# A change to a kernel

A Trainium2 kernel in Tile. Each change is traced through the code before it is run; then its result is given, and at the end why.

## The inputs

From the reference program:

~~~python
D_MODEL = 1024
BATCH = 1
SEQ = 256
DEPTH = 2
HGRN_WIDTH = D_MODEL // 2
HGRN_HEAD_DIM = 128
HGRN_HEADS = HGRN_WIDTH // HGRN_HEAD_DIM
HGRN_CHUNK = 64
HGRN_PROJ = 4 * HGRN_WIDTH
RWKV_WIDTH = D_MODEL // 2
RWKV_HEAD_DIM = 64
RWKV_HEADS = RWKV_WIDTH // RWKV_HEAD_DIM
RWKV_DECAY_LORA = 64
RWKV_AAA_LORA = 64
RWKV_GATE_LORA = 128
RWKV_LN_EPS = 64e-5
RWKV_PROJ = 3 * RWKV_WIDTH + RWKV_DECAY_LORA + RWKV_AAA_LORA + RWKV_GATE_LORA
AR_PROJ = HGRN_PROJ + RWKV_PROJ
ATTN_HEADS = 8
ATTN_HEAD_DIM = D_MODEL // ATTN_HEADS
MOBA_BLOCK = 256
MOBA_TOPK = 3
MOBA_QCHUNK = 64
ROPE_THETA = 10000.0
D_FF = 4 * D_MODEL
PLE_DIM = 256
N_EVEN = (DEPTH + 1) // 2
N_ODD = DEPTH // 2
NORM_EPS = 1e-6
DEPTH_2 = 1
CHUNK = 64
D_MIX = D_MODEL
C_CONV = D_MIX // 4
CONV_WIDTH = 31
N_HEADS = 8
HEAD_DIM = 64
D_ATT = N_HEADS * HEAD_DIM
D_Q_LAT = 256
D_KV_LAT = 128
IDX_HEADS = 8
IDX_DIM = 64
TOPK_MAX = 256
Q_BLOCK = 128
C_POOL = D_MIX // 4
POOL_WINDOWS = (2, 4, 8, 16)
N_GROUPS = 4
def setup_inputs(seed=0):
    out = dict(first_inputs(seed))
    for name, value in second_inputs(seed + 1).items():
        if name != "x":
            out[name + "_2"] = value
    return out
def setup_inputs(seed=0):
    import zlib
    import numpy as np
    out = dict(_drawn_inputs(seed))
    spreads = {}
    factors = {'hgrn_lb': 3.672,
     'hgrn_onorm': 2.802,
     'rwkv_w2': 8.0,
     'rwkv_a2': 3.958,
     'rwkv_kk': 8.0,
     'rwkv_ka': 2.883,
     'rwkv_ln_w': 3.048,
     'rwkv_ln_b': 6.899,
     'q_norm': 8.0,
     'k_norm': 8.0,
     'norm1_g_2': 8.0,
     'conv_b_2': 8.0,
     'conv_ln_g_2': 8.0,
     'conv_ln_b_2': 8.0,
     'q_norm_g_2': 8.0,
     'kv_norm_g_2': 8.0,
     'w_uq_2': 3.973,
     'w_uk_2': 3.839,
     'pool_scale_2': 7.923,
     'norm2_g_2': 6.173,
     'router_g_b_2': 8.0,
     'router_e_b_2': 8.0}
    for name, (base, spread) in spreads.items():
        noise = np.random.default_rng([zlib.crc32(name.encode()), seed]).standard_normal(out[name].shape)
        drawn = base * np.exp(spread * noise) if base else spread * noise
        out[name] = jnp.asarray(drawn.astype(out[name].dtype))
    for name, factor in factors.items():
        out[name] = (out[name] * factor).astype(out[name].dtype)
    return out
~~~

## The kernel

This version passes the check below. Parts that the changes do not touch are left out, as marked.

~~~python
from contextlib import ExitStack
import numpy as np
import concourse.bass as bass
import concourse.tile as tile
from concourse import mybir
from concourse._compat import with_exitstack
F32 = mybir.dt.float32
F32R = mybir.dt.float32r
U8 = mybir.dt.uint8
BF16 = mybir.dt.bfloat16
I32 = mybir.dt.int32
AF = mybir.ActivationFunctionType
ALU = mybir.AluOpType
AX = mybir.AxisListType
PSUM = bass.MemoryType.PSUM
S = 256
D = 1024
KT = 8
# ... lines 19 to 22 left out
def _layout_cols():
    o = 0
    for name, n in (("attn_norm0", 8), ("attn_norm1", 8), ("mlp_norm0", 8), ("mlp_norm1", 8), ("mu", 14),
                    ("w0", 4), ("a0", 4), ("k_k", 4), ("k_a", 4), ("r_k", 4), ("lb", 12), ("norm1_g", 8),
# ... lines 27 to 33 left out
def tile_body(ctx, tc, a, out, stop=None, dbg=None):
    nc = tc.nc
    V, A, G, T = nc.vector, nc.scalar, nc.gpsimd, nc.tensor
    mult, add, sub, amax = ALU.mult, ALU.add, ALU.subtract, ALU.max
    const = ctx.enter_context(tc.tile_pool(name="const", bufs=1))
    keep = ctx.enter_context(tc.tile_pool(name="keep", bufs=1))
    wpool = []
    wsp = []
    w0 = ctx.enter_context(tc.tile_pool(name="w0", bufs=1))
    pa = ctx.enter_context(tc.tile_pool(name="pa", bufs=4, space=PSUM))
# ... lines 44 to 46 left out
    def psb():
        return ppool[0].tile([128, 512], F32, name="pb")
    def psf():
        return ppool[1].tile([128, 512], F32, name="pf")
    def dump(name, ap):
        if dbg is not None and name in dbg:
            nc.sync.dma_start(dbg[name], ap)
    x = keep.tile([128, 2, D], F32, name="x")
    for tb in range(2):
# ... lines 56 to 67 left out
    def row_bcast(pool, name, src, n):
        t = pool.tile([128, n], F32, name=name)
        nc.scalar.dma_start(t, src.partition_broadcast(128))
        return t
    def slab(src, k, n):
        t = wpool[-1].tile([128, k, n], F32, name="w", tag="w", padded_shape=[128, 2048 // n, n])
        nc.sync.dma_start(t, src.rearrange("(k p) n -> p k n", p=128))
        return t
    def split_tile(src, k, n):
        t = wsp[-1].tile([128, 2, k, n], F32R, name="s", tag="s", padded_shape=[128, 2, 1024 // n, n])
        hi, lo = t[:, 0], t[:, 1]
        A.copy(hi, src)
        V.tensor_tensor(lo, src, hi, sub)
        return hi, lo
    def split_rows(src, k, n):
        t = slab(src, k, n)
# ... lines 84 to 89 left out
    def split_cols(src, n):
        t = slab(src, KT, n)
        return [split_tile(t[:, :, c:c + 128], KT, 128) for c in range(0, n, 128)]
# ... lines 93 to 96 left out
    def split(dst, i, src, scale=None, bias=None):
        if scale is None:
            A.copy(dst[0], src)
            V.tensor_tensor(dst[1], src, dst[0], sub)
        else:
            A.activation(dst[0], src, AF.Copy, scale=scale)
            V.scalar_tensor_tensor(dst[1], src, scale, dst[0], op0=mult, op1=sub)
    def pair(name):
        return (w0.tile([128, KT, S], F32R, name=name + "h"), w0.tile([128, KT, S], F32R, name=name + "l"))
    def rsqrt_small(outap, inap, scale, eps):
        n = inap.shape[-1]
        G.tensor_scalar(outap, inap, scale, eps, op0=mult, op1=add)
        G.tensor_tensor(outap, outap, mhalf[:, :n], ALU.pow)
    def token_rstd(name):
        ss = w0.tile([128, 2], F32, name="ss", bufs=2)
        rs = keep.tile([128, 2], F32, name=name)
        for tb in range(2):
            junk = w0.tile([128, D], BF16, name="junk")
            A.activation(junk, x[:, tb, :], AF.Square, accum_out=ss[:, tb:tb + 1])
        rsqrt_small(rs, ss, 1.0 / D, EPS)
        return rs, ss
    def transpose_tokens(src, dst, kts, evac):
        for k0 in range(0, len(kts), 2):
            p = psb()
            for i, kt in enumerate(kts[k0:k0 + 2]):
                for tb in range(2):
                    T.transpose(p[:, i * 256 + tb * 128:i * 256 + tb * 128 + 128], src(tb, kt), ident)
            for i, kt in enumerate(kts[k0:k0 + 2]):
                evac(kt, p[:, i * 256:(i + 1) * 256])
    def alt(i):
        return A if i % 2 else V
    def scaled(i, dst, src, s):
        if i % 2:
            A.activation(dst, src, AF.Copy, scale=s)
        else:
            V.tensor_scalar(dst, src, s, None, op0=mult)
    def plain(i, dst, src):
        if i % 2:
            A.copy(dst, src)
        else:
            V.tensor_copy(dst, src)
    def x_to_features(gain):
        xT = pair("xT")
        def ev(kt, p):
            split((xT[0][:, kt, :], xT[1][:, kt, :]), kt, p, None if gain is None else gain[:, kt:kt + 1])
        transpose_tokens(lambda tb, kt: x[:, tb, kt * 128:(kt + 1) * 128], xT, list(range(KT)), ev)
# ... lines 143 to 149 left out
    def dense_tok(act, nkt, src, ncol, consume):
        for n0 in range(0, ncol, 1024):
# ... lines 152 to 154 left out
            for k0 in range(0, nkt, ks):
                w = split_rows(src[k0 * 128:(k0 + ks) * 128, n0:n0 + nn], ks, nn)
# ... lines 157 to 169 left out
    def dense_tok1(act, nkt, src, consume):
        acc = [psa(), psa()]
        for k0 in range(0, nkt, 4):
            w = slab(src[k0 * 128:(k0 + 4) * 128, :], 4, 512)
# ... lines 174 to 177 left out
        for tb in range(2):
# ... lines 179 to 182 left out
    def mixer0(aT):
        es = ctx.enter_context(ExitStack())
        wpool.append(es.enter_context(tc.tile_pool(name="wp0", bufs=3)))
        ppool.append(es.enter_context(tc.tile_pool(name="pb0", bufs=4, space=PSUM)))
        R = es.enter_context(tc.tile_pool(name="R0", bufs=1))
        RW = es.enter_context(tc.tile_pool(name="R0w", bufs=2))
        def r4(shape, name):
            return R.tile(shape, F32, name=name, tag="r4", bufs=17)
        def h4(shape, name):
            return R.tile(shape, F32, name=name, tag="h4", bufs=8)
        cst = R.tile([128, 642], F32, name="c0")
        nc.scalar.dma_start(cst, a["c0"])
        maskE, maskL, scan0, hind = (cst[:, 0:256], cst[:, 256:384], cst[:, 384:640], cst[:, 640:642])
        lvl = R.tile([128, 15 * 128], U8, name="lvl")
        lvf = wpool[-1].tile([128, 15 * 128], F32, name="lvf", tag="w")
        nc.scalar.dma_start(lvf, a["lvl"])
        V.tensor_copy(lvl, lvf)
        ones64 = R.tile([128, 128], F32, name="ones64")
# ... lines 201 to 205 left out
        g2w = R.tile([128, 512], F32, name="g2w")
        nc.scalar.dma_start(g2w, a["rwkv_g2"])
        rows = row_bcast(R, "rows0", a["rows0"], 1536)
        onorm, ln_w, ln_b = rows[:, 0:512], rows[:, 512:1024], rows[:, 1024:1536]
        omu = R.tile([128, 14], F32, name="omu")
        V.tensor_scalar(omu, col("mu", 0, 14), -1.0, 1.0, op0=mult, op1=add)
        hw0 = R.tile([128, 8], F32, name="hw0")
        V.tensor_scalar(hw0, col("w0", 0, 8), 0.5, None, op0=mult)
        ka2 = R.tile([128, 8], F32, name="ka2")
        V.tensor_scalar(ka2[:, 0:4], col("k_a", 0, 4), 0.5, None, op0=mult)
        V.tensor_scalar(ka2[:, 4:8], col("k_a", 0, 4), -0.5, 1.0, op0=mult, op1=add)
        rkind = R.tile([128, 4, 2], F32, name="rkind")
# ... lines 218 to 221 left out
        lt = R.tile([128, 4, 8], F32, name="lt")
# ... lines 223 to 228 left out
        rs, _ = token_rstd("rs0")
        xn = [r4([128, D], f"xn{tb}") for tb in range(2)]
        for tb in range(2):
            V.tensor_scalar(xn[tb], x[:, tb, :], rs[:, tb:tb + 1], None, op0=mult)
        hT = w0.tile([128, KT, S], F32, name="hT0", tag="xTh")
        transpose_tokens(lambda tb, kt: xn[tb][:, kt * 128:(kt + 1) * 128], hT, list(range(KT)),
                         lambda kt, p: scaled(kt, hT[:, kt, :], p, col("attn_norm0", kt)))
        def proj(c0, use, ps):
            w = slab(a["w_in_ar"][:, c0:c0 + 256], KT, 256)
            for i in range(2):
                p = ps()[:, 0:256]
                mm_feat(p, w, hT, KT, i * 128)
                use(i, p)
        def shifted(dst, p, t):
            e = RW.tile([128, S + 1], F32, name="ext")
# ... lines 244 to 246 left out
        wa = R.tile([128, S], F32, name="wa")
        gd = R.tile([128, S], F32, name="gd")
# ... lines 249 to 267 left out
        for j2 in range(2):
            sq = RW.tile([128, 2, S], F32, name="sq", tag="t2", bufs=4)
# ... lines 270 to 284 left out
        V.tensor_scalar(ta, ta, 0.5, 0.5, op0=mult, op1=add)
# ... lines 286 to 290 left out
        tot = R.tile([128, 8, 2], F32, name="tot")
# ... lines 292 to 298 left out
        pc = R.tile([128, 4], F32, name="pc")
# ... lines 300 to 305 left out
        for m in range(2):
            for h in range(2):
# ... lines 308 to 312 left out
                bd.append(t)
# ... lines 314 to 316 left out
        rh = r4([128, 4, S], "rh")
        V.tensor_tensor(rh, rx, eL, mult)
        V.tensor_tensor(rx, rx, kp, mult)
        bon = R.tile([128, 2, 8], F32, name="bon")
# ... lines 321 to 327 left out
        for m in range(2):
            f = RW.tile([128, 4, 128], F32, name="bkf", tag="t2", bufs=4)
# ... lines 330 to 341 left out
        for b in range(2):
# ... lines 343 to 354 left out
            for j in range(4):
                js = slice(2 * j, 2 * j + 2)
                for m in range(2):
                    p = psb()
                    for h in range(2):
                        for q, r in enumerate((al, rh)):
# ... lines 361 to 370 left out
        for l in range(1, 7):
            for b in range(2):
                for hh in range(2):
                    hs = slice(4 * hh, 4 * hh + 4)
                    Wm = RW.tile([128, 4, 128], F32, name="Wm", bufs=3)
# ... lines 376 to 408 left out
        Sbd = R.tile([128, 4, 128], F32, name="Sbd")
        G.memset(Sbd[0:64, :, 64:128], 0.0)
        G.memset(Sbd[64:128, :, 0:64], 0.0)
        for b in range(2):
            bs = slice(b * 128, b * 128 + 128)
            X = RW.tile([128, 512], F32, name="X", tag="t2", bufs=4)
            SA = RW.tile([128, 512], F32, name="SA", tag="t2", bufs=4)
# ... lines 416 to 441 left out
            for j in range(4):
                if b:
                    T.matmul(py[:, j * 128:(j + 1) * 128], rh[:, j, bs], Sbd[:, j, :], start=True, stop=False,
# ... lines 445 to 450 left out
            st = RW.tile([128, 8, 4], F32, name="st")
            y = RW.tile([128, 512], F32, name="y", tag="t2", bufs=4)
            y2 = RW.tile([128, 512], F32, name="y2", tag="t2", bufs=4)
# ... lines 454 to 485 left out
        for j2 in range(2):
            def useq(i, p):
                th = RW.tile([128, S], F32, name="th")
                A.activation(th, p, AF.Tanh, scale=0.5)
                V.scalar_tensor_tensor(q[:, 2 * j2 + i, :], th, 1.0, p, op0=add, op1=mult)
# ... lines 491 to 495 left out
        def useg(tb, h, p):
            th = RW.tile([128, 512], F32, name="thg", tag="t2", bufs=4)
            A.activation(th, p, AF.Tanh, scale=0.5)
            V.scalar_tensor_tensor(hg[:, tb, :], th, 1.0, p, op0=add, op1=mult)
            G.tensor_tensor(hg[:, tb, :], hg[:, tb, :], onorm, mult)
        dense_tok1(hT, KT, a["w_in_ar"][:, 1024:1536], usev)
        dense_tok1(hT, KT, a["w_in_ar"][:, 1536:2048], useg)
        ST = h4([128, 2, 4, 128], "ST")
        STx = R.tile([128, 4, 128], F32, name="STx")
# ... lines 505 to 551 left out
        for b in range(2):
# ... lines 553 to 558 left out
            st = RW.tile([128, 4, 2], F32, name="hst")
            o = RW.tile([128, 512], F32, name="ho", tag="t2", bufs=4)
# ... lines 561 to 572 left out
        es.close()
    def ffn(l):
        rs, _ = token_rstd(f"rsf{l}")
        rs2 = keep.tile([128, 2], F32, name=f"rsf2{l}")
        G.tensor_tensor(rs2, rs, rs, mult)
# ... lines 578 to 580 left out
        def up(j):
# ... lines 582 to 585 left out
            mm_feat3(p, wu.pop(j), xT, KT)
            r = work.tile([128, S], F32, name="relu")
            A.activation(r, p, AF.Relu)
            u = work.tile([128, S], F32, name="u")
            uh = work.tile([128, S], F32R, name="uh", bufs=3)
            ul = work.tile([128, S], F32R, name="ul", bufs=3)
            V.scalar_tensor_tensor(u, p, 0.0, r, op0=amax, op1=mult)
            A.copy(uh, u)
            G.tensor_tensor(ul, u, uh, sub)
            us[j] = uh, ul
        def down(j):
            if j % 2 == 0:
                for i, w in enumerate(split_rows(a["w_down"][l][j * 128:(j + 2) * 128, :], 2, 1024)):
                    wd[j + i] = w
            w, (uh, ul) = wd.pop(j), us.pop(j)
            for tb in range(2):
                ts = slice(tb * 128, tb * 128 + 128)
                for h in range(2):
                    hs = slice(h * 512, h * 512 + 512)
                    mm3(acc[tb][h], (uh[:, ts], ul[:, ts]), (w[0][:, hs], w[1][:, hs]), j == 0, j == 31)
        up(0)
        for j in range(32):
            if j < 31:
                up(j + 1)
            down(j)
        for h in range(2):
# ... lines 612 to 622 stand in the diff
        ss = work.tile([128, 2, 2], F32, name="pss")
        rh = keep.tile([128, 2], F32, name=f"rh{l}")
        for tb in range(2):
            for h in range(2):
                p = psb()
                for k in range(2):
                    T.matmul(p, pT[:, k, tb * 128:(tb + 1) * 128], w[:, k, h * 512:(h + 1) * 512],
                             start=(k == 0), stop=(k == 1))
                junk = work.tile([128, 512], BF16, name="junk2")
                A.activation(junk, p, AF.Square, accum_out=ss[:, tb, h:h + 1])
                V.tensor_tensor(pg[:, tb, h * 512:(h + 1) * 512], p, gr[:, h * 512:(h + 1) * 512], mult)
# ... lines 634 to 639 stand in the diff
            A.activation(th, p, AF.Tanh, scale=0.5)
            V.scalar_tensor_tensor(th, th, 1.0, pg[:, tb, h * 512:(h + 1) * 512], op0=add, op1=mult)
            xs = x[:, tb, h * 512:(h + 1) * 512]
            V.scalar_tensor_tensor(xs, th, rh[:, tb:tb + 1], xs, op0=mult, op1=add)
        dense_tok(xT, KT, a["ple_gate"][l], D, gate)
    def attention(oT):
        es = ctx.enter_context(ExitStack())
        R = es.enter_context(tc.tile_pool(name="R1", bufs=1))
        RW = es.enter_context(tc.tile_pool(name="R1w", bufs=3))
        rot = R.tile([128, 2, 2, 64], F32, name="rot")
        nc.scalar.dma_start(rot, a["rot"].rearrange("p (a b f) -> p a b f", a=2, b=2))
        cm = R.tile([128, 128], F32, name="cm")
        nc.scalar.dma_start(cm, a["causal"])
        gains = row_bcast(R, "gains", a["qkn"], 256)
        tab = R.tile([128, 2, 2, 2, 128], F32, name="tab")
        for m in range(2):
            for tb in range(2):
                g1, g2 = gains[:, m * 128:m * 128 + 64], gains[:, m * 128 + 64:m * 128 + 128]
                cos, sin = rot[:, 0, tb, :], rot[:, 1, tb, :]
                G.tensor_tensor(tab[:, m, 0, tb, 0:64], g1, cos, mult)
                G.tensor_tensor(tab[:, m, 0, tb, 64:128], g2, cos, mult)
                V.scalar_tensor_tensor(tab[:, m, 1, tb, 0:64], g2, -1.0, sin, op0=mult, op1=mult)
                G.tensor_tensor(tab[:, m, 1, tb, 64:128], g1, sin, mult)
        rs, ss = token_rstd("rs1")
        epsx = R.tile([128, 2], F32, name="epsx")
        G.tensor_scalar(epsx, ss, EPS / D, EPS * EPS, op0=mult, op1=add)
        xT = x_to_features(col("attn_norm1", 0, 8))
        v = R.tile([128, 2, D], F32, name="v")
        qk = {}
        rr = R.tile([128, 2, 2, 8], F32, name="rr")
        def usev(tb, h, p):
            A.activation(v[:, tb, h * 512:(h + 1) * 512], p, AF.Copy, scale=rs[:, tb:tb + 1])
        def useqk(m, half):
            def use(tb, _, p):
                sq = RW.tile([128, 512], F32, name="sq", bufs=2)
# ... lines 675 to 679 left out
                d = qk[m, tb, half] = R.tile([128, 512], F32, name="qk", bufs=6)
# ... lines 681 to 691 left out
        def head(h):
# ... lines 693 to 698 left out
            t = RW.tile([128, 512], F32, name="qkT")
# ... lines 700 to 704 left out
            e = RW.tile([128, 384], F32, name="e")
            st = RW.tile([128, 12], F32, name="ast")
# ... lines 707 to 717 left out
            V.reciprocal(st[:, 10:12], st[:, 6:8])
            V.tensor_scalar(e[:, 0:128], e[:, 0:128], st[:, 10:11], None, op0=mult)
            V.tensor_scalar(e[:, 128:384], e[:, 128:384], st[:, 11:12], None, op0=mult)
            p = psb()
            for i, o in enumerate((0, 2, 1)):
                T.transpose(p[:, i * 128:(i + 1) * 128], e[:, o * 128:(o + 1) * 128], ident)
            eT = RW.tile([128, 384], F32, name="eT")
            A.copy(eT, p[:, 0:384])
            p = psb()
            T.matmul(p[:, 0:256], v[:, 0, hs], eT[:, 0:256], start=True, stop=True)
            T.matmul(p[:, 128:256], v[:, 1, hs], eT[:, 256:384], start=False, stop=True, skip_group_check=True)
            split((oT[0][:, h, :], oT[1][:, h, :]), h, p[:, 0:256])
        dense_tok(xT, KT, a["w_qkv"][:, 2048:3072], 1024, usev)
        for half in range(2):
            for m in range(2):
                o = m * 1024 + half * 512
                dense_tok(xT, KT, a["w_qkv"][:, o:o + 512], 512, useqk(m, half))
            for h in range(4):
                head(4 * half + h)
        es.close()
    def modulation(R):
        th = R.tile([128, 8], F32, name="cth")
        cond = R.tile([128, 8, 32], F32, name="cond")
        A.activation(th, col("c", 0, 8), AF.Tanh, scale=0.5)
        V.scalar_tensor_tensor(th, th, 1.0, col("c", 0, 8), op0=add, op1=mult)
        V.tensor_scalar(cond, th[:, :, None].to_broadcast([128, 8, 32]), 0.5, None, op0=mult)
# ... lines 744 to 768 stand in the diff
        return mc.rearrange("p g (s h) i -> p (g s) (h i)", s=2), gates, part
    def second(R, mcf, gates, yT):
# ... lines 771 to 776 stand in the diff
        nc.scalar.dma_start(smallw, a["smallw"])
        w_uq = smallw[:, 0:1024].rearrange("p (k n) -> p k n", k=2)
        w_uk, w_uv = smallw[:, 1024:1536], smallw[:, 1536:2048]
        pool_w = smallw[:, 2048:2304].rearrange("p (i n) -> p i n", i=2)
        c2 = R2.tile([128, 128 + 512], F32, name="c2")
        nc.scalar.dma_start(c2, a["c2"])
# ... lines 783 to 805 stand in the diff
        G.memset(kib[0:64, 1, :], 0.0)
        def use0(i, p):
            if i == 0:
                A.copy(ck, p)
            else:
                V.tensor_copy(kib[0:64, 0, :], p[0:64, :])
                V.tensor_copy(kib[64:128, 1, :], p[64:128, :])
        proj(0, use0)
        qi = R2.tile([128, 4, S], F32, name="qi")
        for j2 in range(2):
            proj(256 + 256 * j2, lambda i, p: plain(i, qi[:, 2 * j2 + i, :], p))
        wf8 = R2.tile([8, S], F32, name="wf8")
        proj(1792, lambda i, p: V.tensor_scalar(wf8, p[0:8, :], 512.0 ** -0.5, None, op0=mult), 1)
        p = psb()
        for tb in range(2):
            T.transpose(p[:, tb * 8:tb * 8 + 8], wf8[:, tb * 128:(tb + 1) * 128], ident[0:8, 0:8])
        wit = R2.tile([128, 2, 8], F32, name="wit")
        V.tensor_copy(wit, p[:, 0:16].rearrange("p (b h) -> p b h", b=2))
        sel = []
        for b in range(2):
            nk = 128 * (b + 1)
            sc = R2.tile([128, nk], F32, name=f"sc{b}")
            for j in range(4):
                p = psb()
                p2 = p[:, 0:2 * nk].rearrange("p (h k) -> p h k", h=2)
                T.matmul(p2, qi[:, j, b * 128:(b + 1) * 128], kib[:, :, 0:nk], start=True, stop=True)
                rel = RW.tile([128, 2, 256], F32, name="rel")
# ... lines 833 to 840 left out
            for r in range(8):
                m8 = RW.tile([128, 8], F32, name="m8")
# ... lines 843 to 845 left out
            sel.append(sc)
        cg = t2([128, 2, S], "cg")
        csq = t2([128, 2, S], "csq")
# ... lines 849 to 852 left out
        rq = R2.tile([128, 2], F32, name="rq")
        p = psb()
        for tb in range(2):
# ... lines 856 to 860 left out
        qT = R2.tile([128, 4, S], F32, name="qT")
# ... lines 862 to 866 left out
        for tb in range(2):
            T.transpose(p[:, tb * 128:(tb + 1) * 128], ck[:, tb * 128:(tb + 1) * 128], ident)
        ks = R2.tile([128, 4], F32, name="ks")
        for tb in range(2):
            junk = RW.tile([128, 128], BF16, name="kj")
            A.activation(junk, p[:, tb * 128:(tb + 1) * 128], AF.Square, accum_out=ks[:, tb:tb + 1])
        rsqrt_small(ks[:, 2:4], ks[:, 0:2], 1.0 / 128, EPS)
        kn = R2.tile([128, 2, 128], F32, name="kn")
        for tb in range(2):
            V.scalar_tensor_tensor(kn[:, tb, :], p[:, tb * 128:(tb + 1) * 128], ks[:, 2 + tb:3 + tb], kvg, op0=mult, op1=mult)
        p = psb()
        for tb in range(2):
            T.transpose(p[:, tb * 128:(tb + 1) * 128], kn[:, tb, :], ident)
        ckT = R2.tile([128, S], F32, name="ckT")
        A.copy(ckT, p[:, 0:256])
        kbd = []
        for j in range(4):
            t = t2([128, 2, S], f"kbd{j}")
            kbd.append(t)
# ... lines 886 to 891 left out
        vv = R2.tile([128, 2, 512], F32, name="vv")
# ... lines 893 to 896 left out
        for j in range(4):
            e = RW.tile([128, 2, 384], F32, name="de")
            for b in range(2):
# ... lines 900 to 904 left out
                st = RW.tile([128, 8], F32, name="dst")
# ... lines 906 to 915 left out
            for i in range(2):
# ... lines 917 to 919 left out
                eT = RW.tile([128, 384], F32, name="deT")
# ... lines 921 to 927 left out
        u = R2.tile([128, 2, 30 + S], F32, name="u")
        G.memset(u[:, :, 0:30], 0.0)
        av = t2([128, 2, S], "av")
        proj(1024, lambda i, p: A.copy(av[:, i, :], p))
        def useg(i, p):
            th = RW.tile([128, S], F32, name="cgt")
            A.activation(th, p, AF.Tanh, scale=0.5)
            V.scalar_tensor_tensor(u[:, i, 30:], th, 1.0, av[:, i, :], op0=add, op1=mult)
        proj(1280, useg)
        ckh = R2.tile([128, 2, 31], F32, name="ckh")
        V.tensor_scalar(ckh, col("conv_k", 0, 62).rearrange("p (i w) -> p i w", i=2), 0.5, None, op0=mult)
        cv = t2([128, 2, S], "cv")
# ... lines 940 to 945 left out
        hln = R2.tile([128, 4], F32, name="hln")
# ... lines 947 to 949 left out
        for tb in range(2):
            for i in range(2):
                T.transpose(p[:, tb * 256 + i * 128:tb * 256 + (i + 1) * 128], cv[:, i, tb * 128:(tb + 1) * 128], ident)
        ct = t2([128, 2, 256], "ct")
        bs_ = R2.tile([128, 2, 6], F32, name="bns")
        mv = R2.tile([128, 2, 4], F32, name="mv")
        for tb in range(2):
# ... lines 957 to 960 left out
        for tb in range(2):
# ... lines 962 to 966 left out
        for i in range(2):
            yh = RW.tile([128, S], F32, name="yh")
            th = RW.tile([128, S], F32, name="cgt")
            V.tensor_scalar(yh, p[:, i * 256:(i + 1) * 256], hln[:, i:i + 1], hln[:, 2 + i:3 + i], op0=mult, op1=add)
            A.activation(th, yh, AF.Tanh)
            V.scalar_tensor_tensor(yh, th, 1.0, yh, op0=add, op1=mult)
            split((yT[0][:, i, :], yT[1][:, i, :]), i, yh)
        pe = R2.tile([128, 2, 16 + S], F32, name="pe")
        s2 = R2.tile([128, 2, 16 + S], F32, name="s2")
        s4 = R2.tile([128, 2, 16 + S], F32, name="s4")
        G.memset(pe[:, :, 0:16], 0.0)
        proj(1536, lambda i, p: plain(i, pe[:, i, 16:], p))
        G.memset(s2[:, :, 0:16], 0.0)
        G.memset(s4[:, :, 0:16], 0.0)
        G.tensor_tensor(s2[:, :, 1:], pe[:, :, 1:], pe[:, :, 0:15 + S], add)
        G.tensor_tensor(s4[:, :, 2:], s2[:, :, 2:], s2[:, :, 0:14 + S], add)
        G.tensor_tensor(s2[:, 1, 4:], s4[:, 1, 4:], s4[:, 1, 0:12 + S], add)
        G.tensor_copy(s2[64:128, 0, :], s4[64:128, 0, :])
        G.tensor_copy(s4[64:128, 1, :], s2[64:128, 1, :])
        G.tensor_tensor(s2[64:128, 1, 8:], s4[64:128, 1, 8:], s4[64:128, 1, 0:8 + S], add)
        pm = t2([128, 2, S], "pm")
        G.tensor_tensor(pm, s2[:, :, 16:], pinv, mult)
        G.tensor_tensor(pm, pm, pe[:, :, 16:], sub)
        for i in range(2):
            p = psb()
# ... lines 992 to 998 stand in the diff
        return es, mixres
    def moe(R, mcf, gates):
        es = ctx.enter_context(ExitStack())
        R3 = es.enter_context(tc.tile_pool(name="R3", bufs=1))
        RW = es.enter_context(tc.tile_pool(name="R3w", bufs=2))
        gs = R3.tile([128, 8], F32, name="gs3")
        V.scalar_tensor_tensor(gs, mcf[:, 4, :], 1.0, col("norm2_g", 0, 8), op0=add, op1=mult)
        sh = mcf[:, 3, :]
        c3 = R3.tile([128, 36 + 128 + 128 + 32 + 32], F32, name="c3")
        nc.scalar.dma_start(c3, a["c3"])
        iota, tri, base32, gbase = c3[:, 0:128], c3[:, 128:256], c3[:, 256:288], c3[:, 288:320]
        rb = row_bcast(R3, "rb", a["router_b"], 36)
        rw = R3.tile([128, 8, 36], F32, name="rw")
        nc.scalar.dma_start(rw, a["router_w"].rearrange("(k p) n -> p k n", p=128))
        rs, _ = token_rstd("rs3")
        xn = R3.tile([128, 2, D], F32, name="xn3")
        for tb in range(2):
            V.tensor_scalar(xn[:, tb, :], x[:, tb, :], rs[:, tb:tb + 1], None, op0=mult)
        hT = w0.tile([128, KT, S], F32, name="hT3", tag="xTh")
        def affine(i, dst, p, kt):
            if i % 2:
                A.activation(dst, p, AF.Identity, scale=gs[:, kt:kt + 1], bias=sh[:, kt:kt + 1])
            else:
                V.tensor_scalar(dst, p, gs[:, kt:kt + 1], sh[:, kt:kt + 1], op0=mult, op1=add)
        transpose_tokens(lambda tb, kt: xn[:, tb, kt * 128:(kt + 1) * 128], hT, list(range(KT)),
                         lambda kt, p: affine(kt, hT[:, kt, :], p, kt))
        lg = R3.tile([128, 2, 36], F32, name="lg")
        p = psb()
        for tb in range(2):
            for k in range(KT):
                T.matmul(p[:, tb * 36:tb * 36 + 36], hT[:, k, tb * 128:(tb + 1) * 128], rw[:, k, :],
                         start=(k == 0), stop=(k == KT - 1))
        V.tensor_tensor(lg, p[:, 0:72].rearrange("p (b n) -> p b n", b=2), rb[:, None, :].to_broadcast([128, 2, 36]), add)
        dump("lg", lg)
        s1 = R3.tile([128, 2, 8], F32, name="s1")
        t4 = R3.tile([128, 2, 4], F32, name="t4")
        go = R3.tile([128, 2, 4], F32, name="go")
        el = R3.tile([128, 2, 8], F32, name="el")
        t32 = R3.tile([128, 2, 32], F32, name="t32")
        oh = R3.tile([128, 2, 2, 8], F32, name="oh")
        cs = R3.tile([128, 2, 8], F32, name="cs")
        OH = R3.tile([128, 2, 2, 32], F32, name="OH")
        M = R3.tile([128, 2, 32], F32, name="M")
        bc = lambda ap, n: ap.to_broadcast([128, 2, n])
        def first_max(dst, src, mx, n):
            V.tensor_reduce(mx, src, AX.X, amax)
            V.tensor_tensor(dst, src, bc(mx, n), ALU.is_equal)
# ... lines 1046 to 1061 left out
        gt = R3.tile([128, 2, 2], F32, name="gt3")
# ... lines 1063 to 1072 left out
        T.matmul(p[:, 32:64], tri, M[:, 1, :], start=True, stop=False)
        T.matmul(p[:, 32:64], ones, M[:, 0, :], start=False, stop=True)
        T.matmul(p[:, 64:96], ones, M[:, 0, :], start=True, stop=False)
        T.matmul(p[:, 64:96], ones, M[:, 1, :], start=False, stop=True)
        rk = R3.tile([128, 3, 32], F32, name="rk")
        V.tensor_copy(rk, p[:, 0:96].rearrange("p (b n) -> p b n", b=3))
        over = R3.tile([128, 2, 32], F32, name="over")
        slot = R3.tile([128, 2, 2], F32, name="slot")
        V.tensor_tensor(t32, rk[:, 0:2, :], base32[:, None, :].to_broadcast([128, 2, 32]), add)
        for r in range(1, 8):
            V.tensor_scalar(over, rk[:, 0:2, :], 32.0 * r, 992.0, op0=ALU.is_ge, op1=mult)
            V.tensor_tensor(t32, t32, over, add)
        for k in range(2):
            V.tensor_tensor(over, t32, OH[:, :, k, :], mult)
            V.tensor_reduce(slot[:, :, k:k + 1], over, AX.X, add)
        dump("slot", slot)
        dump("gt", gt)
        cmax = R3.tile([128, 9], F32, name="cmax")
        cint = R3.tile([128, 1], I32, name="cint")
        V.tensor_reduce(cmax[:, 0:1], rk[:, 2, :], AX.X, amax)
        for r in range(1, 8):
            V.tensor_scalar(cmax[:, r:r + 1], cmax[:, 0:1], 32.0 * r, None, op0=ALU.is_gt)
        V.tensor_reduce(cmax[:, 8:9], cmax[:, 1:8], AX.X, add)
        V.tensor_copy(cint, cmax[:, 8:9])
        more = R3.tile([128, 4], F32, name="more")
        V.tensor_scalar(more, slot.rearrange("p b k -> p (b k)"), -1024.0, None, op0=add)
# ... lines 1099 to 1104 stand in the diff
            o2 = RW.tile([128, 2, 128], F32, name="o2")
            for tb in range(2):
                c0, c1 = sl[:, 2 * tb:2 * tb + 1], sl[:, 2 * tb + 1:2 * tb + 2]
                V.tensor_scalar(oo[:, tb, :], iota, c0, None, op0=ALU.is_equal)
                V.scalar_tensor_tensor(oo[:, tb, :], iota, c1, oo[:, tb, :], op0=ALU.is_equal, op1=add)
                V.tensor_scalar(og[:, tb, :], iota, c0, gt[:, tb, 0:1], op0=ALU.is_equal, op1=mult)
                V.tensor_scalar(o2[:, tb, :], iota, c1, gt[:, tb, 1:2], op0=ALU.is_equal, op1=mult)
                V.tensor_tensor(og[:, tb, :], og[:, tb, :], o2[:, tb, :], add)
            xg = RW.tile([128, 8, 128], F32, name="xg")
            for k0 in range(0, 8, 4):
                p = psb()
                for i in range(4):
                    for tb in range(2):
                        T.matmul(p[:, i * 128:(i + 1) * 128], xn[:, tb, (k0 + i) * 128:(k0 + i + 1) * 128], oo[:, tb, :],
                                 start=(tb == 0), stop=(tb == 1))
                for i in range(4):
                    affine(i, xg[:, k0 + i, :], p[:, i * 128:(i + 1) * 128], k0 + i)
            hp = []
# ... lines 1123 to 1130 stand in the diff
                hp.append(p)
            th = RW.tile([128, 512], F32, name="mth")
            A.activation(th, hp[0], AF.Tanh, scale=0.5)
            V.scalar_tensor_tensor(th, th, 1.0, hp[0], op0=add, op1=mult)
            V.scalar_tensor_tensor(th, th, 0.5, hp[1], op0=mult, op1=mult)
            p = psb()
            for i in range(4):
                T.transpose(p[:, i * 128:(i + 1) * 128], th[:, i * 128:(i + 1) * 128], ident)
            ht = RW.tile([128, 4, 128], F32, name="ht")
            A.copy(ht, p.rearrange("p (i s) -> p i s", i=4))
            p = psb()
            for tb in range(2):
                T.transpose(p[:, tb * 128:(tb + 1) * 128], og[:, tb, :], ident)
            ogT = RW.tile([128, 256], F32, name="ogT")
            A.copy(ogT, p[:, 0:256])
# ... lines 1146 to 1153 stand in the diff
                y = RW.tile([128, 512], F32, name="y3")
                A.copy(y, p)
                for tb in range(2):
                    T.matmul(acc[tb][h], ogT[:, tb * 128:(tb + 1) * 128], y, start=first, stop=last)
# ... lines 1158 to 1167 stand in the diff
            group(sg[:, g, :], a["exp_w1"][es4], a["exp_w3"][es4], a["exp_w2"][es4], acc, g == 0, g == 7)
        add_moe(acc)
        rounds = nc.values_load(cint[0:1, 0:1], min_val=0, max_val=7)
        with tc.If(rounds > 0):
            with tc.For_i(0, rounds, 1):
                with tc.For_i(0, 32, 4) as e0:
                    acc = [[psa() for h in range(2)] for tb in range(2)]
                    es4 = bass.ds(e0, 4)
# ... lines 1176 to 1230 stand in the diff
    def fcol(v):
        return np.ascontiguousarray(v.reshape(-1, 128).T)
    mu = g["rwkv_mu"][0]
    parts = {
        "attn_norm0": fcol(g["attn_norm"][0]), "attn_norm1": fcol(g["attn_norm"][1]),
        "mlp_norm0": fcol(g["mlp_norm"][0]), "mlp_norm1": fcol(g["mlp_norm"][1]),
        "mu": fcol(np.concatenate([mu[1536:1792], mu[512:1024], mu[0:512], mu[1024:1536]])),
        "w0": fcol(g["rwkv_w0"][0]), "a0": fcol(g["rwkv_a0"][0]), "k_k": fcol(g["rwkv_kk"][0]),
        "k_a": fcol(g["rwkv_ka"][0]), "r_k": fcol(g["rwkv_rk"][0]),
        "lb": np.ascontiguousarray(g["hgrn_lb"].reshape(3, 4, 128).transpose(2, 1, 0)).reshape(128, 12),
        "norm1_g": fcol(g["norm1_g_2"][0]), "norm2_g": fcol(g["norm2_g_2"][0]), "cq_g": fcol(g["q_norm_g_2"][0]),
        "conv_k": np.ascontiguousarray(g["conv_k_2"][0].reshape(31, 2, 128).transpose(2, 1, 0)).reshape(128, 62),
        "conv_b": fcol(g["conv_b_2"][0]), "conv_ln_g": fcol(g["conv_ln_g_2"][0]),
        "conv_ln_b": fcol(g["conv_ln_b_2"][0]), "pool_scale": fcol(g["pool_scale_2"][0]), "c": fcol(g["c_2"][0]),
    }
    d = {"x": g["x"][0], "cols": np.concatenate([parts[n] for n in COLS], 1)}
    i = np.arange(128)
    d["ident"] = np.eye(128, dtype=f)
    s, t = i[:, None], i[None, :]
    scan0 = np.broadcast_to((np.arange(S) % 64 != 0), (128, S))
    hind = (i[:, None] // 64 == np.arange(2)[None, :])
    d["c0"] = np.concatenate([s < t, s <= t, s > t, scan0, hind], 1).astype(f)
    up = [((s ^ t) >> l == 1) & (s < t) for l in range(7)]
    d["lvl"] = np.concatenate(up + [m.T for m in up] + [s == t], 1).astype(f)
    lora = np.zeros((128, 2, 512), f)
    lora[0:64, 0] = g["rwkv_w2"][0]
# ... lines 1257 to 1264 left out
    d["ple_proj"], d["ple_norm"], d["ple_gate"] = g["ple_proj"], g["ple_norm"], g["ple_gate"]
# ... lines 1266 to 1276 left out
    d["w_z"] = np.concatenate([w[:, 768:896], ki, ki, w[:, 896:1408], w[:, 512:768], w[:, 0:512], w[:, 1480:1736],
                               w[:, 1472:1480], np.zeros((D, 120), f)], 1)
# ... lines 1279 to 1291 left out
    d["router_w"] = np.concatenate([g["router_g_w_2"][0], g["router_e_w_2"][0].reshape(D, 32)], 1)
# ... lines 1293 to 1297 left out
    d["final_g"] = g["final_g_2"]
    return d
def kernel(**inputs):
# ... lines 1301 to 1306 left out
    for name, v in host(inputs).items():
        v = np.ascontiguousarray(v)
        arrays[f"in_{name}_dram"] = v
        args[name] = nc.dram_tensor(f"in_{name}_dram", v.shape, _mybir.dt.from_np(v.dtype), kind="ExternalInput").ap()
    out = nc.dram_tensor("out_0_dram", (S, D), F32, kind="ExternalOutput").ap()
# ... lines 1312 to 1314 left out
    return r.results[0]["out_0_dram"].reshape(1, S, D)
~~~

## The check

Each version is built for the chip and then run in the instruction-level simulator with its race detector on. The run must end, and the outputs must be finite and agree with the reference within bounds. A version can fail by a data race, a semaphore race, a deadlock, NaN or inf, wrong values, a read of memory that it has not written, or a refusal by the build. The simulator fills memory that was never written with NaN and refuses most reads of bytes that still belong to an earlier tile. Tile gives a tile its slot at its first write; tiles of one tag take their slots in the order in which the code first writes them, while other ready work may be reordered; a deadlock over slots is found when the kernel is built. The race detector takes semaphore waits and drains, with what follows from them, as order. Queue order serves between TensorE's matmuls and transposes, except in the row-tile case below; on another engine it does not order a compute instruction's write after an earlier compute instruction's read, whatever the distance. It also counts as data races, when nothing orders them, two engines on one PSUM bank and 32-partition quadrant, reads included; two matmuls from different row tiles of one tiling mode into one bank and quadrant; and two Pool instructions in which different Q7 cores both read or both write the same 16 partitions, the cores being counted from each operand's start partition. A wait on an engine's compute instruction covers its earlier compute instructions. Most reads of SBUF or PSUM bytes last written under another tensor's name are refused, padding included.

## Change 1, to the kernel above

~~~diff
--- before.py
+++ after.py
@@ -612,11 +612,10 @@
             for tb in range(2):
                 xs = x[:, tb, h * 512:(h + 1) * 512]
                 V.scalar_tensor_tensor(xs, acc[tb][h], rs2[:, tb:tb + 1], xs, op0=mult, op1=add)
-    def ple(l):
+    def ple_rows(l):
         pT = work.tile([128, 2, S], F32, name="pT")
         nc.scalar.dma_start(pT, a["pT"][l].rearrange("(k p) t -> p k t", p=128))
-        w = wf.tile([128, 2, D], F32, name="wf", tag="wf")
-        nc.sync.dma_start(w, a["ple_proj"][l].rearrange("(k p) n -> p k n", p=128))
+        w = slab(a["ple_proj"][l], 2, D)
         gr = work.tile([128, D], F32, name="rowb", bufs=1)
         nc.scalar.dma_start(gr, a["ple_norm"][l].partition_broadcast(128))
         pg = work.tile([128, 2, D], F32, name="pg", bufs=1)
@@ -634,6 +633,9 @@
         G.tensor_tensor(rh, ss[:, :, 0], ss[:, :, 1], add)
         rsqrt_small(rh, rh, 1.0 / D, EPS)
         G.tensor_scalar(rh, rh, 0.5, None, op0=mult)
+        return pg, rh
+    def ple(l, rows):
+        pg, rh = rows
         xT = x_to_features(None)
         def gate(tb, h, p):
             th = work.tile([128, 512], F32, name="th")
@@ -744,25 +746,25 @@
         mc = R.tile([128, 3, 4, 4], F32, name="mc")
         gates = [R.tile([128, D], F32, name=f"gate{n}") for n in range(2)]
         def part(g):
-            mb = R.tile([128, 512], F32, name="mb")
+            mb = R.tile([128, 512], F32, name="mb", bufs=2)
             for q in range(4):
                 nc.scalar.dma_start(mb[32 * q:32 * q + 32], a["mod_b"][g * 2048 + q * 512:g * 2048 + q * 512 + 512].partition_broadcast(32))
-            p = psb()
+            p = psf()
             for k in range(KT):
-                w = wf.tile([128, 2048], F32, name="wf", tag="wf")
+                w = wm.tile([128, 2048], F32, name="wm", tag="w")
                 nc.sync.dma_start(w, a["mod_w"][k * 128:(k + 1) * 128, g * 2048:(g + 1) * 2048])
                 for q in range(4):
                     T.matmul(p[32 * q:32 * q + 32, :], cond[:, k, :], w[:, q * 512:(q + 1) * 512],
                              start=(k == 0), stop=(k == KT - 1))
             V.tensor_tensor(mb, p, mb, add)
-            p = psb()
+            p = psf()
             for i in range(4):
                 T.transpose(p[:, i * 128:(i + 1) * 128], mb[:, i * 128:(i + 1) * 128], ident)
             V.tensor_copy(mc[:, g], p.rearrange("p (i q r) -> p q i r", i=4, q=4)[:, :, :, 0])
             for n, (gg, q0) in enumerate(((1, 0), (2, 2))):
                 for i in range(2):
                     if gg == g:
-                        p = psb()
+                        p = psf()
                         T.matmul(p, ident[:, 32 * (q0 + i):32 * (q0 + i) + 1].to_broadcast([128, 128]), mb,
                                  start=True, stop=True)
                         A.copy(gates[n][:, i * 512:(i + 1) * 512], p)
@@ -771,6 +773,8 @@
         es = ctx.enter_context(ExitStack())
         R2 = es.enter_context(tc.tile_pool(name="R2", bufs=1))
         RW = es.enter_context(tc.tile_pool(name="R2w", bufs=2))
+        def t2(shape, name):
+            return R2.tile(shape, F32, name=name, tag="t2", bufs=9)
         gs = R2.tile([128, 8], F32, name="gs")
         V.scalar_tensor_tensor(gs, mcf[:, 1, :], 1.0, col("norm1_g", 0, 8), op0=add, op1=mult)
         smallw = R2.tile([128, 2304], F32, name="smallw")
@@ -783,23 +787,23 @@
         dmask, pinv = c2[:, 0:128], c2[:, 128:640].rearrange("p (i t) -> p i t", i=2)
         kvg = row_bcast(R2, "kvg", a["kv_g"], 128)
         rs, _ = token_rstd("rs2")
-        xn = [wf.tile([128, D], F32, name="xnw", tag="wf") for tb in range(2)]
-        for tb in range(2):
-            V.tensor_scalar(xn[tb], x[:, tb, :], rs[:, tb:tb + 1], None, op0=mult)
+        xn = {}
+        for h in range(2):
+            for tb in range(2):
+                t = xn[tb, h] = t2([128, 2, S], "xn").rearrange("p a b -> p (a b)")
+                V.tensor_scalar(t, x[:, tb, h * 512:(h + 1) * 512], rs[:, tb:tb + 1], None, op0=mult)
         hT = pair("xT")
         def ev(kt, p):
             t = RW.tile([128, S], F32, name="hf")
             V.tensor_scalar(t, p, gs[:, kt:kt + 1], mcf[:, 0, kt:kt + 1], op0=mult, op1=add)
             split((hT[0][:, kt, :], hT[1][:, kt, :]), kt, t)
-        transpose_tokens(lambda tb, kt: xn[tb][:, kt * 128:(kt + 1) * 128], None, list(range(KT)), ev)
+        transpose_tokens(lambda tb, kt: xn[tb, kt // 4][:, kt % 4 * 128:(kt % 4 + 1) * 128], None, list(range(KT)), ev)
         def proj(c0, use, n=2):
             w = split_cols(a["w_z"][:, c0:c0 + 128 * n], 128 * n)
             for i in range(n):
                 p = psb()[:, 0:256]
                 mm_feat3(p, w[i], hT, KT)
                 use(i, p)
-        def t2(shape, name):
-            return R2.tile(shape, F32, name=name, tag="t2", bufs=9)
         ck = R2.tile([128, S], F32, name="ck")
         kib = t2([128, 2, S], "kib")
         G.memset(kib[64:128, 0, :], 0.0)
@@ -992,7 +996,7 @@
             T.matmul(p[:, 0:256], pool_w[:, i, :], pm[:, i, :], start=True, stop=True)
             split((yT[0][:, 6 + i, :], yT[1][:, 6 + i, :]), i, p[:, 0:256], col("pool_scale", i))
         def mixres(tb, h, p):
-            t = work.tile([128, 512], F32, name="th")
+            t = t2([128, 2, S], "mix").rearrange("p a b -> p (a b)")
             hs = slice(h * 512, h * 512 + 512)
             V.tensor_tensor(t, p, gates[0][:, hs], mult)
             V.tensor_tensor(x[:, tb, hs], x[:, tb, hs], t, add)
@@ -1099,6 +1103,15 @@
         sg = R3.tile([128, 8, 4], F32, name="sg")
         V.tensor_tensor(sg, slot.rearrange("p b k -> p (b k)")[:, None, :].to_broadcast([128, 8, 4]),
                         gbase.rearrange("p (g c) -> p g c", g=8), sub)
+        slots = ([(wm, "w")] * 2 + [(we, "w")] * 4 + [(wpool[-1], "w")] * 3 + [(wsp[-1], "s")] * 4
+                 + [(w0, "aTh"), (w0, "aTl"), (w0, "xTl")])
+        turn = [0]
+        def expert(src):
+            pool, tag = slots[turn[0] % len(slots)]
+            turn[0] += 1
+            t = pool.tile([128, 4, 512], F32, name="ew", tag=tag)
+            nc.sync.dma_start(t, src.rearrange("e p n -> p e n"))
+            return t
         def group(sl, w1, w3, w2, acc, first, last):
             oo = RW.tile([128, 2, 128], F32, name="oo")
             og = RW.tile([128, 2, 128], F32, name="og")
@@ -1123,8 +1136,7 @@
             for w in (w1, w3):
                 p = psb()
                 for k in range(KT):
-                    t = wpool[-1].tile([128, 4, 512], F32, name="w", tag="w")
-                    nc.sync.dma_start(t, w[:, k * 128:(k + 1) * 128, :].rearrange("e p n -> p e n"))
+                    t = expert(w[:, k * 128:(k + 1) * 128, :])
                     for e in range(4):
                         T.matmul(p[32 * e:32 * e + 32, :], xg[:, k, 32 * e:32 * e + 32], t[:, e, :],
                                  start=(k == 0), stop=(k == KT - 1))
@@ -1146,8 +1158,7 @@
             for h in range(2):
                 p = psb()
                 for i in range(4):
-                    t = wpool[-1].tile([128, 4, 512], F32, name="w", tag="w")
-                    nc.sync.dma_start(t, w2[:, i * 128:(i + 1) * 128, h * 512:(h + 1) * 512].rearrange("e p n -> p e n"))
+                    t = expert(w2[:, i * 128:(i + 1) * 128, h * 512:(h + 1) * 512])
                     for e in range(4):
                         T.matmul(p[32 * e:32 * e + 32, :], ht[:, i, 32 * e:32 * e + 32], t[:, e, :],
                                  start=(i == 0), stop=(i == 3))
@@ -1158,10 +1169,11 @@
         def add_moe(acc):
             for h in range(2):
                 for tb in range(2):
-                    t = work.tile([128, 512], F32, name="th")
+                    t = RW.tile([128, 512], F32, name="mth")
                     hs = slice(h * 512, h * 512 + 512)
                     V.tensor_tensor(t, acc[tb][h], gates[1][:, hs], mult)
                     V.tensor_tensor(x[:, tb, hs], x[:, tb, hs], t, add)
+        fg = row_bcast(R3, "fg", a["final_g"], D)
         acc = [[psa() for h in range(2)] for tb in range(2)]
         for g in range(8):
             es4 = slice(4 * g, 4 * g + 4)
@@ -1176,55 +1188,49 @@
                     group(more, a["exp_w1"][es4], a["exp_w3"][es4], a["exp_w2"][es4], acc, True, True)
                     add_moe(acc)
                     V.tensor_scalar(more, more, -128.0, None, op0=add)
-        es.close()
-    def finish():
-        fg = work.tile([128, D], F32, name="rowb", bufs=1)
-        nc.scalar.dma_start(fg, a["final_g"].partition_broadcast(128))
         rs, _ = token_rstd("rs4")
         for tb in range(2):
-            o = work.tile([128, D], F32, name="o")
+            o = wsp[-1].tile([128, D], F32, name="o", tag="s")
             V.scalar_tensor_tensor(o, x[:, tb, :], rs[:, tb:tb + 1], fg, op0=mult, op1=mult)
             nc.sync.dma_start(out[tb * 128:(tb + 1) * 128, :], o)
+        es.close()
     aT = pair("aT")
     mixer0(aT)
     ppool[:] = [ctx.enter_context(tc.tile_pool(name="pb", bufs=3, space=PSUM)),
                 ctx.enter_context(tc.tile_pool(name="pf", bufs=1, space=PSUM))]
     RM = ctx.enter_context(tc.tile_pool(name="RM", bufs=1, reuse_waits="tile"))
-    ew = ctx.enter_context(ExitStack())
-    wpool.append(ew.enter_context(tc.tile_pool(name="wp", bufs=3, reuse_waits="tile")))
-    wsp.append(ew.enter_context(tc.tile_pool(name="ws", bufs=4, reuse_waits="tile")))
-    wf = ew.enter_context(tc.tile_pool(name="wf", bufs=2, reuse_waits="tile"))
+    wm = ctx.enter_context(tc.tile_pool(name="wm", bufs=2, reuse_waits="tile"))
+    wpool.append(ctx.enter_context(tc.tile_pool(name="wp", bufs=3, reuse_waits="tile")))
+    wsp.append(ctx.enter_context(tc.tile_pool(name="ws", bufs=4, reuse_waits="tile")))
     e1 = ctx.enter_context(ExitStack())
     work = e1.enter_context(tc.tile_pool(name="work1", bufs=2, reuse_waits="tile"))
     dense_tok(aT, KT, a["w_out_ar"], D, residual)
     dump("x1", x)
+    rows = ple_rows(0)
     ffn(0)
     dump("x2", x)
-    ple(0)
+    ple(0, rows)
     dump("x3", x)
+    mcf, gates, part = modulation(RM)
     oT = pair("aT")
     attention(oT)
     dense_tok(oT, KT, a["w_o"], D, residual)
     dump("x4", x)
-    mcf, gates, part = modulation(RM)
+    part(0)
+    rows = ple_rows(1)
     ffn(1)
-    ple(1)
+    ple(1, rows)
     dump("x5", x)
+    part(1)
+    part(2)
     e1.close()
-    part(0)
     yT = pair("aT")
     es, mixres = second(RM, mcf, gates, yT)
-    part(1)
-    part(2)
-    work = es.enter_context(tc.tile_pool(name="work2", bufs=2, reuse_waits="tile"))
     dense_tok(yT, KT, a["w_out2"], D, mixres)
     es.close()
-    ew.close()
     dump("x6", x)
-    work = ctx.enter_context(tc.tile_pool(name="work3", bufs=2, reuse_waits="tile"))
-    wpool.append(ctx.enter_context(tc.tile_pool(name="we", bufs=10, reuse_waits="tile")))
+    we = ctx.enter_context(tc.tile_pool(name="we", bufs=4, reuse_waits="tile"))
     moe(RM, mcf, gates)
-    finish()
 def host(inputs):
     f = np.float32
     g = {k: np.asarray(v) for k, v in inputs.items()}
~~~

### Trace

1. Hunks, in order.
- `ple` splits into `ple_rows` (returns `pg, rh`) and `ple(l, rows)`; `ple_proj` now comes through `slab`, tag "w" of `wp`.
- `part`: `mb` gets `bufs=2`, `psb` becomes `psf`, and weights go to `wm`, tag "w".
- `second`: `t2` moves up; `xn` becomes four [128,512] views of t2 tiles.
- `mixres`: temporary from t2.
- `moe`: `expert` deals weight tiles over 16 slots in several pools; `add_moe` uses `mth` of `RW`; `fg` enters R3; the final norm is done before `es.close()`.
- Driver: `wm`, `wp` and `ws` live to the end; `we` falls from 10 to 4; `ple_rows` precedes `ffn`; `modulation` and its parts move ahead.

2. `w = slab(a["ple_proj"][l], 2, D)`. Shape is [128,2,1024], padded [128,2048//1024=2,1024], 8 KiB, and the DRAM view "(k p) n" with 256 rows gives k=2. The matmul reads `w[:, k, h*512:(h+1)*512]`, inside the tile. It is read only within `ple_rows`, so it does not hold one of the three slots through `ffn`.

3. Do `pg` and `rh` survive `ffn`? `pg` and `rowb` have one buffer in `work`. `ple_rows(0)` writes `pg`; the printed part of `ffn` writes `relu`, `u`, `uh`, `ul`, other names. `gate` in `ple(0, rows)` reads `pg`. The second `pg` is first written in `ple_rows(1)`, after every reader of the first in code order, so its slot wait has a satisfiable source. `rh0` and `rh1` are separate names in `keep`. The values of `pg` depend on `pT`, `ple_proj` and `ple_norm`, not on x, so moving them before `ffn` leaves them unchanged.

4. `part` with one `pf` bank: can it wait on itself? First trip: p accumulates over k=0..7 in four 32-partition quadrants, one column tile each, `start` at k=0 only. `V.tensor_tensor(mb, p, mb, add)` is its last reader. The second `psf()` is first written by the transposes and last read by `V.tensor_copy(mc...)`. For g=1 and g=2, two further tiles are each drained by `A.copy(gates...)` before the next. Each new tile is written after the old one's last reader in code, and that reader needs no later tile. No cycle arises, and no neighbouring call holds a `pf` tile across `part` in the printed lines.

5. `mb` with two buffers: four DMAs fill partitions 0-31, 32-63, 64-95 and 96-127, so all 128 rows are written before the add. Parts 0, 1 and 2 use slots 0, 1, 0. Part 2's DMAs must wait for part 0's transposes, earlier in code. `mcf` rows: g=0 gives 0 and 1, g=1 gives 2 and 3, g=2 gives 4 and 5. `second` reads 0 and 1, `moe` reads 3 and 4; all three parts are now called before `second`. `gates[0]` is filled at g=1 and `gates[1]` at g=2, both before `mixres` and `add_moe`.

6. `xn` in `second`. Tiles are (tb,h) = (0,0),(1,0),(0,1),(1,1), each 512 columns. For kt=0 the source is `xn[tb,0][:,0:128]`; kt=5 gives `xn[tb,1][:,128:256]`; kt=7 gives columns 384:512. These equal x columns kt*128 onward. `t2` is now defined before use.

7. Slots of t2: the tag has 9. Four xn tiles, then `kib`, `cg`, `csq`, `kbd0`, `kbd1` make nine; `kbd2` and `kbd3` take slots of xn, whose transposes into `hT` lie earlier. `av`, `cv`, `ct` and `pm` come after. At most kib, cg, csq and four kbd need coexist, seven. The four `mix` tiles follow `pm`; each is written and read by two adjacent V instructions. They are allocated before `es.close()`, since `dense_tok(yT...)` precedes it. No cycle over these slots.

8. `expert`: list length is 2+4+3+4+3=16. Sizes: [128,4,512] F32 is 8 KiB; "s" slots are 2*1024*4=8 KiB; `aTh`, `aTl` and `xTl` are 8*256*4=8 KiB. The repeat counts equal each pool's `bufs`. Who still needs `aTh`/`aTl`? `yT`, last read by `dense_tok(yT, ...)`, earlier. `xTl`: the low half of `hT` in `second`, last read by its projections. `hT3` occupies `xTh`, not listed. Each expert tile is written whole by one DMA before its four matmuls, so neither old bytes nor padding is read.

9. Counts: each `group` takes 8+8+2*4=24 tiles. Group 0 uses turns 0-23, group 3 72-95, group 7 168-191. The dynamic body starts at 192, index 0, and uses 24. Turn 16 reuses a `wm` slot after turn 0's matmuls, which need nothing from turn 16. Python's counter is traced once in the loop, so the addresses are fixed there; the back edge is a full barrier by default.

10. `mth` shared by `group` and `add_moe`: two buffers of 2 KiB. In `group`, `th` ends at its transposes; `add_moe` then writes four in turn, each consumed by the following V instruction. `fg` is written once before the groups by a DMA and read after the loop. `o` takes 4 KiB of an 8 KiB "s" slot, written whole, then stored.

11. Space in `moe`, in bytes. Visible or inferable constants: cols 174 columns, 704; ident and `ones` about 512 each; `mhalf` small: about 1792. `keep`: 8192+11*32=8544. `w0`: 32768+2048+64=34880. RM: 32+1024+192+8192+4096=13536. Weights: 16384+24576+32768+32768=106496. R3: about 17728 with `fg` 4096. R3w: (1024*3+4096+2048+2048+1024+2048)*2=28672. Sum 211648 against about 208 KiB; about 1,200 remain. R3 tiles in left-out lines 1046-1072 are not counted.

12. Space in `attention`: common part 1792+8544+34880+13536+73728=132480. `work1` printed: pT 4096, rowb 4096, pg 8192, pss 64, junk2 2048, th 4096, relu 2048, u 2048, uh and ul 6144: 32832. R1: 27424. R1w printed: 4096+6144+4608+192+4608=19648. Sum 212384, leaving 608. The change adds 2048 here through `mb`. Temporaries in lines 681-717 are left out, so the total cannot be formed fully. The Trainium skill's SBUF page puts the usable figure at only about 208 KiB. `second` shrinks: `work2` with its 4096 goes while `mb` adds 2048.

13. PSUM: pa 4, pb 3, pf 1 make 8 banks. Operands: no GpSimd instruction gains a PSUM operand; the new V instructions have at most one PSUM input, as the Trainium skill's PSUM page requires. New Pool neighbours in `ple_rows` cover partitions from 0, so each core works on its own rows.

14. Weighing: no data, order or slot fault was found. The only open danger is a refusal for space, with printed sums just under the limit in two phases and a few unseen tiles. The riskiest new access is an expert DMA into `aTh`/`aTl`/`xTl`; it is closed by `dense_tok(yT, KT, a["w_out2"], D, mixres)` and, for `xTl`, the projections of `second` standing earlier, with the tile release waiting on their matmuls. The forecast is a pass, with a build refusal as the alternative.

Verdict before the run: it passes the check (chance of passing: 73 in 100).

### Result

The version passed the check.

## Why change 1 passed

A near version deadlocked:

~~~text
DeadlockException: Deadlock detected!
Tile ew_10071 (needed by I-9983, BassTileConditionalBlock from kernel.py::1185) is waiting for a slot of tag 'w' of pool 'wm' (bufs=2); only 1 of that tag's slots is held (by fg_9743), but this control-flow block can't start until as many are free as its body uses.
If the tiles on a line above must be live at the same time, raise bufs= for their tag or give some of them another tag.
  line 1320, in kernel: with _tile.TileContext(nc) as tc:
~~~

From that version to this one:

~~~diff
--- before.py
+++ after.py
@@ -1105,5 +1105,5 @@
                         gbase.rearrange("p (g c) -> p g c", g=8), sub)
         slots = ([(wm, "w")] * 2 + [(we, "w")] * 4 + [(wpool[-1], "w")] * 3 + [(wsp[-1], "s")] * 4
-                 )
+                 + [(w0, "aTh"), (w0, "aTl"), (w0, "xTl")])
         turn = [0]
         def expert(src):
@@ -1174,9 +1174,7 @@
                     V.tensor_tensor(t, acc[tb][h], gates[1][:, hs], mult)
                     V.tensor_tensor(x[:, tb, hs], x[:, tb, hs], t, add)
+        fg = row_bcast(R3, "fg", a["final_g"], D)
         acc = [[psa() for h in range(2)] for tb in range(2)]
         for g in range(8):
-            if g == 7:
-                fg = wm.tile([128, D], F32, name="fg", tag="w", padded_shape=[128, 2048])
-                nc.scalar.dma_start(fg, a["final_g"].partition_broadcast(128))
             es4 = slice(4 * g, 4 * g + 4)
             group(sg[:, g, :], a["exp_w1"][es4], a["exp_w3"][es4], a["exp_w2"][es4], acc, g == 0, g == 7)
@@ -1191,5 +1189,4 @@
                     add_moe(acc)
                     V.tensor_scalar(more, more, -128.0, None, op0=add)
-        es.close()
         rs, _ = token_rstd("rs4")
         for tb in range(2):
@@ -1197,4 +1194,5 @@
             V.scalar_tensor_tensor(o, x[:, tb, :], rs[:, tb:tb + 1], fg, op0=mult, op1=mult)
             nc.sync.dma_start(out[tb * 128:(tb + 1) * 128, :], o)
+        es.close()
     aT = pair("aT")
     mixer0(aT)
~~~

The easiest place to break was the runtime block under `with tc.If(rounds > 0):`. Its `group(more, ...)` draws 24 tiles (8 + 8 + 8) through `expert`. The list has 16 entries, so every entry is drawn, including both `(wm, "w")` slots. The rule comes from the message: the block "can't start until as many are free as its body uses". A tile in one of those tags that is written before the block, not used in it, and read after it by work that needs the block's result therefore blocks the block for good.

`fg` lives exactly that long: it is loaded before the block and read by the final `V.scalar_tensor_tensor(o, ...)`. The line that keeps this right is `fg = row_bcast(R3, "fg", a["final_g"], D)`. It gives `fg` its own `R3` slot, and `es.close()` now follows the last read, so `R3` is still open.

The near version wrote `fg = wm.tile(..., tag="w", ...)` at `g == 7`. The message names that `fg` as the holder of one of the two `wm` slots, while `ew` of the conditional block needs both. That build stopped with no program.

The other listed slots are free at the block: `yT` and the low half of `hT` have their last readers earlier, and `o` takes its "s" slot later.

On a chip. No chip run of this version is shown, and a pass in the simulator leaves that open.

The trace in hindsight. The forecast was right, but the deciding risk was only partly tested. Step 10 records `fg` as "read after the loop" and step 1 places it in `R3`; together with the counts of step 9 this gives the answer. No step asks which tiles in the expert tags stay live across the conditional block. Step 8 closes the `w0` reuse soundly.

Step 12 is false: "R1: 27424". The printed tiles give 1024 + 512 + 1024 + 4096 + 32 + 8192 + 128 + 12288 = 27296, so "Sum 212384, leaving 608" should be 212256 and about 600.

Steps 11 and 12 rest on inferred constants and left-out tiles; step 7 also depends on left-out lines for t2. The pass settles the space doubt: the build fits.

To carry over. When a change deals weight tiles over shared pool tags and a runtime `tc.If` body draws on them, list every tile of those tags written before the block and read after it, and check that the slots left free cover what the body uses.
